# A change to a kernel

A Trainium2 kernel in raw Bass. Each change is traced through the code before it is run; then its result is given, and at the end why.

## The inputs

From the reference program:

~~~python
D_MODEL = 1024
BATCH = 1
SEQ = 2048
DEPTH = 2
DEC_BATCH = 8
DEC_SEQ = 1
PAST_LEN = 16384
PAGE_SIZE = 128
MIX_WIDTH = D_MODEL
GLA_WIDTH = MIX_WIDTH // 2
RET_WIDTH = MIX_WIDTH - GLA_WIDTH
GLA_HEADS = 4
GLA_DV = GLA_WIDTH // GLA_HEADS
GLA_DK = GLA_DV // 2
GLA_RANK = 16
GLA_GATE_TAU = 16.0
RET_HEADS = 4
RET_DV = RET_WIDTH // RET_HEADS
RET_DK = RET_DV // 2
IN_COLS = (2 * GLA_HEADS * GLA_DK + 2 * GLA_WIDTH + GLA_RANK
           + 2 * RET_HEADS * RET_DK + 2 * RET_WIDTH)
CHUNK = 64
ROPE_BASE = 10000.0
EPS = 1e-6
GN_EPS = 1e-5
kernel_name = 'hymba_gla_retnet_hybrid_step'
F32 = jnp.float32
_drawn_inputs = setup_inputs
def setup_inputs(seed: int = 0) -> dict:
    key = jax.random.key(seed)
    ks = jax.random.split(key, 14)
    nrm = jax.random.normal
    return {
        'x_prompt': nrm(ks[0], (BATCH, SEQ, D_MODEL), F32),
        'x_sample': nrm(ks[1], (DEC_BATCH, DEC_SEQ, D_MODEL), F32),
        'state_gla': nrm(ks[2], (DEPTH, DEC_BATCH, GLA_HEADS, GLA_DK, GLA_DV), F32),
        'state_ret': nrm(ks[3], (DEPTH, DEC_BATCH, RET_HEADS, RET_DK, RET_DV), F32),
        'norm_w': 1.0 + 0.05 * nrm(ks[4], (DEPTH, D_MODEL), F32),
        'w_in': nrm(ks[5], (DEPTH, D_MODEL, IN_COLS), F32) * D_MODEL ** -0.5,
        'gla_w2': nrm(ks[6], (DEPTH, GLA_RANK, GLA_HEADS * GLA_DK), F32) * GLA_RANK ** -0.5,
        'gla_b': 0.1 * nrm(ks[7], (DEPTH, GLA_HEADS * GLA_DK), F32),
        'gla_norm_w': 1.0 + 0.05 * nrm(ks[8], (DEPTH, GLA_DV), F32),
        'ret_norm_w': 1.0 + 0.05 * nrm(ks[9], (DEPTH, RET_WIDTH), F32),
        'ret_norm_b': 0.02 * nrm(ks[10], (DEPTH, RET_WIDTH), F32),
        'w_out': nrm(ks[11], (DEPTH, MIX_WIDTH, D_MODEL), F32) * MIX_WIDTH ** -0.5,
        'final_norm_w': 1.0 + 0.05 * nrm(ks[12], (D_MODEL,), F32),
    }
def setup_inputs(seed=0):
    import zlib
    import numpy as np
    out = dict(_drawn_inputs(seed))
    spreads = {}
    factors = {'ret_norm_b': 5.104}
    for name, (base, spread) in spreads.items():
        noise = np.random.default_rng([zlib.crc32(name.encode()), seed]).standard_normal(out[name].shape)
        drawn = base * np.exp(spread * noise) if base else spread * noise
        out[name] = __import__('jax').numpy.asarray(drawn.astype(out[name].dtype))
    for name, factor in factors.items():
        out[name] = (out[name] * factor).astype(out[name].dtype)
    return out
~~~

## The kernel

This version passes the check below. Parts that the changes do not touch are left out, as marked.

~~~python
import itertools
from contextlib import ExitStack
import numpy as np
import concourse.bass as bass
from concourse import mybir
D, SEQ, DEPTH, DECB, PAST = 1024, 2048, 2, 8, 16384
HEADS, DK, DV, RANK = 4, 64, 128, 16
EPS, GN_EPS, TAU, ROPE_BASE = 1e-6, 1e-5, 16.0, 10000.0
TOK = 128
BLK = 512
TPB = BLK // TOK
NBLK = SEQ // BLK
# ... lines 13 to 26 left out
    def __init__(self, sem, per, base=0):
        self.sem, self.per, self.base = sem, per, base
    def at(self, n, k):
        return n * self.per + (self.base + k)
def build(nc, d):
# ... lines 32 to 34 left out
    with ctx:
# ... lines 36 to 50 left out
        y_t = region[:, 0:4096].rearrange("p (t n) -> p t n", t=TPB)
        g_t = region[:, 4096:6144].rearrange("p (h n) -> p h n", h=HEADS)
        o_n = region[:, 6144:8192].rearrange("p (t n) -> p t n", t=TPB)
        yn = region[:, 4096:8192].rearrange("p (t n) -> p t n", t=TPB)
        k_t = region[:, 8192:9216].rearrange("p (i n) -> p i n", i=2)
        rope = sb("rope", [128, 2, BLK])
        ex = sb("ex", [128, 2, 2, BLK])
# ... lines 58 to 81 left out
        yrs = sb("yrs", [128, TPB])
# ... lines 83 to 127 left out
        x_in, nw_in, rope_in, res_in, fin_in = (
            Count(sem(n), k, base) for n, k, base in (("x_in", 64, -64), ("nw_in", 16, 0), ("rope_in", 16, 0), ("res_in", 64, 0), ("fin_in", 16, 0)))
        x_first = [sem(f"x_first{t}") for t in range(TPB)]
        stored = Count(sem("stored"), 64, base=16)
        state_in, state_out, st_saved = sem("state_in"), sem("state_out"), sem("st_saved")
        proj = Count(sem("proj"), 24)
        gate_x, cum_b = Count(sem("gate_x"), 2), Count(sem("cum_b"), 2)
# ... lines 135 to 137 left out
        lr_sb, gate_l, ex_sb, em_sb, ex_one = Count(sem("lr_sb"), 1), Count(sem("gate_l"), 6), Count(sem("ex_sb"), 4), Count(sem("em_sb"), 2), Count(sem("ex_one"), 2)
# ... lines 139 to 144 left out
        mix_sb, y_add, hlo_sb = Count(sem("mix_sb"), 8), Count(sem("y_add"), 8, base=8), Count(sem("hlo_sb"), 8)
        xstat, xn_sb, ystat, yn_sb = Count(sem("xstat"), 4), Count(sem("xn_sb"), 1), Count(sem("ystat"), 4), Count(sem("yn_sb"), 2)
        rstd_o, rstd_x, rstd_y, mlo_sb = Count(sem("rstd_o"), 8), Count(sem("rstd_x"), 1), Count(sem("rstd_y"), 1), Count(sem("mlo_sb"), 8)
        ya_sb, yw_sb = Count(sem("ya_sb"), 2), Count(sem("yw_sb"), 4)
# ... lines 149 to 162 left out
        def load_half(act, n, h):
            act.wait_ge(lo_done, n * 2 * SLOTS + (h + 1))
            cols = GATE // 2 if gate(h) else 512
            layer = min((n + h // (2 * SLOTS)) // NBLK, DEPTH - 1)
            row = layer * SLOTS + h // 2 % SLOTS
            act.dma_start(w_stage[:, h % RING, 0:cols], d["w_slots"][row, :, 512 * (h % 2):512 * (h % 2) + cols]).then_inc(w_loaded[h % RING], 16)
        def split_hi(act, n, h):
# ... lines 170 to 172 left out
            if gate(h):
                src = w_stage[:, h % RING, 0:GATE // 2].rearrange("p (k n) -> p k n", n=RANK)
                nc.scalar.activation(w_gate[:, h % 2 * 4:h % 2 * 4 + 4, 0:RANK], src, ACT.Copy).then_inc(hi_done, 1)
            else:
                c = slice(512 * (h % 2), 512 * (h % 2) + 512)
                nc.scalar.activation(w_hi[:, h // 2 % RING, c], w_stage[:, h % RING, :], ACT.Copy).then_inc(hi_done, 1)
# ... lines 179 to 189 left out
        def blocks(l, body):
            for b in range(NBLK):
                body(l, l * NBLK + b, min(b, 2))
# ... lines 193 to 197 left out
        def tile_stats(vec, buf, t, halves=(0, 1)):
# ... lines 199 to 211 left out
        def next_stats(vec, m, first=False):
# ... lines 213 to 225 left out
        def next_hi(act, m, k):
# ... lines 227 to 230 left out
            nc.scalar.activation(h4, (X if k % 2 == 0 else ATT)[:, :].rearrange("p (t n) -> p t n", t=TPB), ACT.Copy, scale=nw[:, k:k + 1]).then_inc(h_sb.sem, 1)
            act.wait_ge(h_sb.sem, h_sb.at(m, k + 1))
            nc.scalar.activation(h_hi[:, k, :].rearrange("p (t n) -> p t n", t=TPB), h4, ACT.Copy).then_inc(hhi_sb.sem, 1)
# ... lines 234 to 248 left out
        def _(sp):
            def window(n, w):
                sp.wait_ge(slot_used, n * SLOTS + (w + RING))
            def load_next(m, t):
                src = d["x_prompt"] if m < NBLK or m == DEPTH * NBLK else d["acts"]
                if src is d["acts"]:
                    sp.wait_ge(stored.sem, stored.at(m - NBLK + 1, 0))
                c = m % NBLK * BLK + t * TOK
# ... lines 257 to 259 left out
            def store_out(n, t):
                l, b = n // NBLK, n % NBLK
                rows = slice(b * BLK + t * TOK, b * BLK + t * TOK + TOK)
                if l < DEPTH - 1:
                    sp.wait_ge(y_add.sem, y_add.at(n, 4 + t + 1))
                    sp.dma_start(d["acts"][rows, :], y_t[:, t, :]).then_inc(stored.sem, 16)
                else:
                    if t < 2:
                        sp.wait_ge(yn_sb.sem, yn_sb.at(b, t + 1))
                    else:
                        sp.wait_ge(yw_sb.sem, yw_sb.at(b, 2 * t - 2))
                    sp.dma_start(d["y_prompt"][rows, :], yn[:, t, :]).then_inc(stored.sem, 16)
# ... lines 272 to 297 left out
            for n in range(DEPTH * NBLK):
                l, b = n // NBLK, n % NBLK
# ... lines 300 to 302 left out
                for w in range(20):
# ... lines 304 to 314 left out
                    if b == 1:
                        if w == 8:
                            sp.wait_ge(stored.sem, stored.at(n, 0))
# ... lines 318 to 332 left out
                if b == NBLK - 1 and l < DEPTH - 1:
                    sp.wait_ge(gate_x.sem, gate_x.at(n, 2))
                    sp.wait_ge(s_v.sem, s_v.at(l, V_LAST))
                    load_par(l + 1)
                sp.wait_ge(st_ps.sem, st_ps.at(n, 8))
                src = d["x_prompt"] if l == 0 else d["acts"]
                if b == 1:
                    sp.wait_ge(s_v.sem, s_v.at(l, V_SS[1]))
                for t in range(TPB):
                    window(n, 25 + t)
                    sp.dma_start(y_t[:, t, :], src[b * BLK + t * TOK:b * BLK + t * TOK + TOK, :]).then_inc(res_in.sem, 16)
                if b == 0:
                    save_v(l, 1)
                sp.wait_ge(sgla_sb.sem, sgla_sb.at(n, 9))
                if l == DEPTH - 1:
                    sp.dma_start(fin_w, d["fin_w"]).then_inc(fin_in.sem, 16)
                if b == NBLK - 1:
                    sp.wait_ge(sret_sb.sem, sret_sb.at(n, 4))
                    sp.dma_start(d["ret_p"][l, :, :], s_ret[:, :]).then_inc(st_saved, 16)
                    sp.wait_ge(sgla_sb.sem, sgla_sb.at(n, 9))
                    sp.dma_start(d["gla_p"][l, :, :], s_gla[:, :]).then_inc(st_saved, 16)
                if n == (DEPTH - 1) * NBLK + 2:
                    sp.wait_ge(s_v.sem, s_v.at(l, V_LAST))
                    sp.wait_ge(state_out, l * 64 + 64)
                    sp.dma_start(d["y_sample"], ys).then_inc(fin_out, 16)
            for t in range(TPB):
                store_out(DEPTH * NBLK - 1, t)
            sp.wait_ge(x_in.sem, x_in.at(DEPTH * NBLK, 64))
            sp.wait_ge(nw_in.sem, nw_in.at(DEPTH * NBLK, 16))
            sp.wait_ge(fin_out, 16)
            sp.wait_ge(st_saved, 16 * 2 * DEPTH + 32)
            sp.wait_ge(state_out, 16 * 4 * DEPTH)
            sp.wait_ge(stored.sem, stored.at(DEPTH * NBLK, 0))
        @block.gpsimd
        def _(pool):
            pool.memset(half[:, :], -0.5).then_inc(sets, 1)
            pool.memset(spare[:, 31:32], 0.0).then_inc(sets, 1)
            pool.memset(z_u[:, 0:64], 0.0).then_inc(sets, 1)
            pool.memset(lr_s[:, :], 1.0).then_inc(sets, 1)
            pool.memset(a_gla[:, :, :], 0.0).then_inc(sets, 1)
            for c, (s, credit) in enumerate(((lo_done, RING), (slot_used, RING), (stored.sem, 16), (y_add.sem, 8), (st_saved, 32))):
                pool.memset(tmp[:, 0, c:c + 1], 0.0).then_inc(s, credit)
            pool.wait_ge(sets, 5)
            def rsqrt(dst, src, s):
                pool.tensor_tensor(dst, src, half[0:dst.shape[0], 0:dst.shape[-1]], ALU.pow).then_inc(s, 1)
            def final_weight(n, i):
                b, t, c = n % NBLK, 2 + i // 2, slice(512 * (i % 2), 512 * (i % 2) + 512)
                pool.wait_ge(ya_sb.sem, ya_sb.at(b, i // 2 + 1))
                pool.wait_ge(fin_in.sem, fin_in.at(b, 16))
                pool.tensor_tensor(yn[:, t, c], yn[:, t, c], fin_w[:, c], ALU.mult).then_inc(yw_sb.sem, 1)
            pool.wait_ge(xstat.sem, xstat.at(0, 4))
            rsqrt(xrs[:, :], xvar[:, :], rstd_x.sem)
            pool.wait_ge(s_v.sem, s_v.at(0, 4 - 6))
            rsqrt(srs[:, :], svar[:, :], s_p.sem)
            for h in range(2 * AHEAD):
                split_lo(pool, 0, h)
            for l in range(DEPTH):
                def body(l, n, kind):
# ... lines 391 to 398 stand in the diff
                        for g, first in ((0, 10), (1, 22)):
                            t = w - first
                            if 0 <= t < TPB:
                                pool.wait_ge(ostat.sem, ostat.at(n, 3 * (t + 1) if g == 0 else 12 + 4 * (t + 1)))
                                rsqrt(rstd[:, t % 2, :], var[:, t % 2, :], rstd_o.sem)
                        if w == 19:
                            pool.wait_ge(xstat.sem, xstat.at(n + 1, 4))
                            rsqrt(xrs[:, :], xvar[:, :], rstd_x.sem)
                        if w in (19, 20, 21) and kind == 1:
                            pool.wait_ge(s_v.sem, s_v.at(l, V_VAR))
                            c = slice(22 * (w - 19), min(22 * (w - 19) + 22, 64))
                            rsqrt(rs_s[:, c], v_s[:, 0, c], s_p.sem)
                        if 15 <= w < 19:
                                t = w - 15
                                g = 4
                                pool.wait_ge(mhi_sb.sem, mhi_sb.at(n, t + 1))
                                pool.tensor_tensor(m_lo[:, g:g + 4, TOK * t:TOK * t + TOK], tmp[:, t % 2, :].rearrange("p (h n) -> p h n", h=4),
                                                   m_hi[:, g:g + 4, TOK * t:TOK * t + TOK].bitcast(f32), ALU.subtract).then_inc(mlo_sb.sem, 1)
                    if l == DEPTH - 1:
                        pool.wait_ge(ystat.sem, ystat.at(n % NBLK, 4))
                        rsqrt(yrs[:, :], xvar[:, :], rstd_y.sem)
                blocks(l, body)
            for i in range(4):
                final_weight(DEPTH * NBLK - 1, i)
        @block.tensor
        def _(pe):
            pe.wait_ge(const_in, 160)
            for k in range(KT):
                next_transpose(pe, 0, k)
            for l in range(DEPTH):
                def body(l, n, kind):
                    def hT_slot0():
                        pe.wait_ge(hlo_sb.sem, hlo_sb.at(n, 8))
                        if n == 0:
                            sample_transposed(l)
                        if kind == 0:
                            pe.wait_ge(par_in, l * 48 + 48)
                        wait_slot(pe, n, 0)
                        for k in range(KT):
                            r = slice(32 * (k % 4), 32 * (k % 4) + 32)
                            i = pe.matmul(ATT[r, :].rearrange("p (t n) -> p t n", t=TPB), wg[:, k, :], xn[:, :, 128 * k:128 * k + 128], start=(k < 4), stop=(k >= 4))
                        if kind == 0:
                            pe.wait_ge(s_v.sem, s_v.at(l, V_H))
                            for k in range(KT):
                                i = pe.matmul(X[0:16, 256:288], hs[:, k, :], w_gate[:, k, :], start=(k == 0), stop=(k == KT - 1))
                        i.then_inc(slot_used, 1)
                    def sample_transposed(l):
                        pe.wait_ge(s_v.sem, s_v.at(l, 0))
                        for k in range(KT):
                            i = pe.matmul(ST[:, 8 * k:8 * k + 8], xsn[:, 128 * k:128 * k + 128], ident[0:8, 0:8], start=True, stop=True)
                        i.then_inc(xs_t.sem, 1)
                    def unit_slot(u, s):
                        j = 1 + 4 * u + s
                        wait_slot(pe, n, j)
                        r = j % RING
# ... lines 454 to 495 left out
                    def free_sample_bank(u):
                        if u == 1:
                            pe.wait_ge(z_sb.sem, z_sb.at(l, 2))
                        elif u == 2:
                            pe.wait_ge(kn_sb.sem, kn_sb.at(n, 2))
                        elif u == 3:
                            pe.wait_ge(sret_sb.sem, sret_sb.at(n, 4))
                        elif u == 4:
                            pe.wait_ge(z_sb.sem, z_sb.at(l, 5))
                        elif u == 5:
# ... lines 506 to 560 left out
                    def free_bank(u, q):
                        if u == 0:
                            pe.wait_ge(y_add.sem, n * 8 + (4 + q + 1))
                        elif u == 1:
                            pe.wait_ge(q_raw.sem, q_raw.at(n, q + 1)) if q < 2 else pe.wait_ge(k_raw.sem, k_raw.at(n, q - 1))
                        elif u == 2:
                            pe.wait_ge(v_sb.sem, v_sb.at(n, q + 1))
                        elif u == 3:
                            pe.wait_ge(g_silu.sem, g_silu.at(n, q + 1))
                        elif u == 4:
                            pe.wait_ge(qk_gla.sem, qk_gla.at(n, q + 1))
                        elif u == 5:
                            pe.wait_ge(v_sb.sem, v_sb.at(n, 4 + q + 1))
                        elif u == 6:
                            pe.wait_ge(g_silu.sem, g_silu.at(n, 4 + q + 1))
                        else:
                            pe.wait_ge(y_add.sem, y_add.at(n, q + 1))
# ... lines 578 to 640 left out
                    def mixed_t(g, t):
# ... lines 642 to 649 left out
                        elif t < 2:
# ... lines 651 to 655 left out
                            pe.wait_ge(mix_sb.sem, mix_sb.at(n, 4 + t - 1))
                        for h in range(HEADS):
                            i = pe.transpose(dst[:, 128 * h:128 * h + 128], o_n[:, t, 128 * h:128 * h + 128], ident[:, :])
                        i.then_inc(mt_ps.sem, 1)
                    hT_slot0()
                    sample_work(0)
                    for w in range(1, SLOTS):
                        u, s = (w - 1) // 4, (w - 1) % 4
                        if u == 6 and s == 0:
                            pe.wait_ge(mlo_sb.sem, mlo_sb.at(n, 4))
                        unit_slot(u, s)
                        if w == 1:
                            for hf, dst in ((0, ATT), (1, OB)):
                                if hf == 0:
                                    pe.wait_ge(lr_sb.sem, lr_sb.at(n, 1))
                                elif kind == 2:
                                    pe.wait_ge(s_v.sem, s_v.at(l, V_X1))
                                for t2 in range(2):
                                    t = 2 * hf + t2
                                    i = pe.matmul(dst[:, 256 * t2:256 * t2 + 256], lr_t[:, TOK * t:TOK * t + TOK], w2b[:, :], start=True, stop=True)
                                i.then_inc(gate_x.sem, 1)
                        if w == 4:
                            for p, dst in ((0, ATT), (1, OB)):
                                pe.wait_ge(la_sb.sem, la_sb.at(n, 2))
                                for t in range(TPB):
                                    i = pe.matmul(dst[:, TOK * t:TOK * t + TOK], la[:, t, 128 * p:128 * p + 128], cum[:, :], start=True, stop=True)
                                i.then_inc(cum_b.sem, 1)
                        if w in (7, 19):
                            keys_natural(w // 19)
                        for g, first in ((0, 8), (1, 20)):
                            t = w - first
                            if 1 <= t <= TPB:
                                outputs(g, t - 1)
                            if 0 <= t < TPB:
                                scores(g, t)
                            if 1 <= t <= TPB:
                                state_update(g, t - 1)
                        if 13 <= w < 17:
                            mixed_t(0, w - 13)
                        if w in (25, 26):
                            mixed_t(1, 2 * (w - 25))
                            mixed_t(1, 2 * (w - 25) + 1)
                        if 27 <= w < 31:
                            for k in (2 * (w - 27), 2 * (w - 27) + 1):
                                if k == 0:
                                    pe.wait_ge(mix_sb.sem, mix_sb.at(n, 7))
                                if k == 1:
                                    pe.wait_ge(att_sb.sem, att_sb.at(n, 8))
                                    if kind == 0:
                                        pe.wait_ge(vn_sb.sem, vn_sb.at(l, 2))
                                next_transpose(pe, n + 1, k)
                        if w == 31 and n % NBLK == NBLK - 1 and l < DEPTH - 1:
                            pe.wait_ge(mix_sb.sem, mix_sb.at(n, 8))
                            sample_transposed(l + 1)
                        sample_work(w)
# ... lines 711 to 716 stand in the diff
            for h in range(2 * AHEAD):
                split_hi(act, 0, h)
                load_half(act, 0, h + 2)
            for k in range(KT):
                next_hi(act, 0, k)
            for l in range(DEPTH):
                def body(l, n, kind):
                    def z_out(w):
                        u = Z_READ.index(w)
                        if u in (2, 3, 5):
                            act.wait_ge(zt_ps.sem, zt_ps.at(l, {2: 2, 3: 3, 5: 4}[u]))
                        elif u == 0:
                            act.wait_ge(zt_ps.sem, zt_ps.at(l, 1))
                        elif u == 4:
                            act.wait_ge(v_out, l * 32 + 16)
                        act.wait_ge(slot_used, n * SLOTS + (w + RING))
                        dst = z_v if u in (1, 4) else z_u
                        nc.scalar.activation(dst, (ST if Z_BANK[u] == "S" else X)[0:16, :], ACT.Copy).then_inc(z_sb.sem, 1)
                    def sample_work(w):
                        if kind == 1 or kind == 2:
                            return
                        if w == 1:
                            act.wait_ge(slot_used, n * SLOTS + (1 + RING))
                            nc.scalar.activation(z_u[:, 0:64].rearrange("p (a n) -> p a n", a=2)[:, :, 0:RANK], X[0:16, 256:288].rearrange("p (a n) -> p a n", a=2), ACT.Copy).then_inc(z_sb.sem, 1)
                        if w == 2:
                            act.wait_ge(zt_ps.sem, zt_ps.at(l, 1))
                            nc.scalar.activation(lr_s[0:RANK, :], X[0:RANK, 128:136], ACT.Copy)
                            nc.scalar.activation(lr_s[32:32 + RANK, :], X[32:32 + RANK, 128:136], ACT.Copy).then_inc(zt_sb.sem, 1)
                        if w == 3:
                            act.wait_ge(gx_ps.sem, gx_ps.at(l, 1))
                            nc.scalar.activation(gt[:, :], X[:, 144:160], ACT.Abs).then_inc(gl_s.sem, 1)
                            act.wait_ge(gl_s.sem, gl_s.at(l, 1))
                            nc.scalar.activation(gt[:, :], gt[:, :], ACT.Exp, scale=-1.0).then_inc(gl_s.sem, 1)
                            act.wait_ge(gl_s.sem, gl_s.at(l, 2))
                            nc.scalar.activation(gt[:, :], gt[:, :], ACT.Ln, bias=1.0).then_inc(gl_s.sem, 1)
                        if w in (15, 27):
                            act.wait_ge(vn_ps.sem, vn_ps.at(l, 1 + w // 27))
                            nc.scalar.activation(z_v[0:8, :], ATT[0:8, :], ACT.Copy).then_inc(vn_sb.sem, 1)
                        if w in (7, 14, 18, 26):
                            c = (7, 14, 18, 26).index(w)
                            act.wait_ge(zt_ps.sem, zt_ps.at(l, c + 2))
                            nc.scalar.activation(z_t[:, 4 * c:4 * c + 4, :], (X[:, 128:160] if c == 0 else ATT[:, 0:32]).rearrange("p (a b) -> p a b", b=8),
                                                 ACT.Copy).then_inc(zt_sb.sem, 1)
                        if w == 7:
                            act.wait_ge(s_v.sem, s_v.at(l, V_LA))
                            nc.scalar.activation(al[:, :], al[:, :], ACT.Exp, scale=1.0 / TAU).then_inc(al_s.sem, 1)
                        if w == 27:
                            act.wait_ge(zt_sb.sem, zt_sb.at(l, 5))
                            for g in range(2):
                                nc.scalar.activation(sg_s[:, 32 * g:32 * g + 32].rearrange("p (a b) -> p a b", b=8), z_t[:, 4 + 8 * g:8 + 8 * g, :],
                                                     ACT.Tanh, scale=0.5).then_inc(tg_s.sem, 1)
                    for w in range(SLOTS):
                        if w == 1:
# ... lines 770 to 783 stand in the diff
                        if w in (13, 25):
                            g = w // 25
                            if g == 1:
                                act.wait_ge(mix_sb.sem, mix_sb.at(n, 4))
                            for q in range(4):
                                wait_bank(act, n, 2 + 3 * g, q)
                                nc.scalar.activation(g_t[:, q, :], P[q][:, :], ACT.Tanh, scale=0.5).then_inc(g_tanh.sem, 1)
                        if kind == 0 and w in Z_READ:
                            z_out(w)
                        for h in (2 * (w + AHEAD), 2 * (w + AHEAD) + 1):
                            split_hi(act, n, h)
                            load_half(act, n, h + 2)
                        sample_work(w)
                        if w == 2:
                            for hf, src in ((0, ATT), (1, OB)):
                                act.wait_ge(gate_x.sem, gate_x.at(n, hf + 1))
                                nc.scalar.activation(tmp[:, hf, :], src[:, :], ACT.Abs).then_inc(gate_l.sem, 1)
                                act.wait_ge(gate_l.sem, gate_l.at(n, 3 * hf + 1))
                                nc.scalar.activation(tmp[:, hf, :], tmp[:, hf, :], ACT.Exp, scale=-1.0).then_inc(gate_l.sem, 1)
                                act.wait_ge(gate_l.sem, gate_l.at(n, 3 * hf + 2))
                                nc.scalar.activation(tmp[:, hf, :], tmp[:, hf, :], ACT.Ln, bias=1.0).then_inc(gate_l.sem, 1)
# ... lines 805 to 810 stand in the diff
                            for p in range(2):
                                act.wait_ge(ex_sb.sem, ex_sb.at(n, 2 * p + 2))
                                nc.scalar.activation(ex[:, p, :, MID:BLK:TOK], half[:, 0:2 * TPB].rearrange("p (a b) -> p a b", a=2), ACT.Exp, scale=0.0).then_inc(ex_one.sem, 1)
# ... lines 814 to 819 stand in the diff
                                o4 = o_n[:, t, :].rearrange("p (i h n) -> p i h n", i=2, h=2)
                                for hh in range(2):
                                    i = nc.scalar.activation(o4[:, :, hh, :], OUT[hh].rearrange("p (i n) -> p i n", i=2), ACT.Copy)
                                i.then_inc(o_sb.sem, 1)
                        if 14 <= w < 18:
                            t = w - 14
                            act.wait_ge(mt_ps.sem, mt_ps.at(n, t + 1))
                            if t >= 2:
                                act.wait_ge(mlo_sb.sem, mlo_sb.at(n, t - 1))
                            for h in range(HEADS):
                                i = nc.scalar.activation(tmp[:, t % 2, 128 * h:128 * h + 128], X[:, 128 * h:128 * h + 128], ACT.Identity,
                                                         scale=parh[:, 1 + h:2 + h], bias=parh[:, 5 + h:6 + h])
                            i.then_inc(m_aff.sem, 1)
                        if 15 <= w < 19:
                            t = w - 15
                            act.wait_ge(mix_sb.sem, mix_sb.at(n, t + 1))
                            nc.scalar.activation(m_hi[:, 4:8, TOK * t:TOK * t + TOK], tmp[:, t % 2, :].rearrange("p (h n) -> p h n", h=4), ACT.Copy).then_inc(mhi_sb.sem, 1)
# ... lines 837 to 848 stand in the diff
        def _(vec):
            next_stats(vec, 0, first=True)
            vec.wait_ge(const_in, 160)
            vec.wait_ge(sets, 5)
            def step(i):
                i.then_inc(s_v.sem, 1)
            def sample_stats(l, k):
                for s in range(2):
                    i = vec.bn_stats(sbn[:, 6 * s:6 * s + 6], xs[:, 512 * s:512 * s + 512])
                step(i)
                vec.wait_ge(s_v.sem, s_v.at(l, k + 1))
                apart()
                step(vec.bn_aggr(sagg[:, :], sbn[:, :]))
                vec.wait_ge(s_v.sem, s_v.at(l, k + 2))
                step(vec.tensor_tensor(smsq[:, :], sagg[:, 0:1], sagg[:, 0:1], ALU.mult))
                vec.wait_ge(s_v.sem, s_v.at(l, k + 3))
                step(vec.scalar_tensor_tensor(svar[:, :], smsq[:, :], EPS, sagg[:, 1:2], ALU.add, ALU.add))
            def sample_norm(l, first):
                if first:
                    vec.wait_ge(s_p.sem, s_p.at(l, 0))
                    step(vec.tensor_scalar(xsn[:, :], xs[:, :], srs[:, :], None, ALU.mult))
                    step(vec.memset(spare[:, 30:31], 0.0))
                else:
                    vec.wait_ge(s_p.sem, s_p.at(l, 4))
                    vec.wait_ge(v_out, l * 32 + 32)
                    vec.wait_ge(state_out, l * 64 + 64)
                    step(vec.tensor_scalar(xsn[:, :], xs[:, :], srs[:, :], None, ALU.mult))
                    if l < DEPTH - 1:
                        step(vec.memset(spare[:, 30:31], 0.0))
                        return
                    vec.wait_ge(fin_in.sem, fin_in.at(2, 16))
                    step(vec.scalar_tensor_tensor(ys[:, :], xs[:, :], srs[:, :], fin_w[0:8, :], ALU.mult, ALU.mult))
            vec.tensor_scalar(gmask[:, :], rmask[:, 0:TOK], 0.0, None, ALU.is_gt)
            vec.tensor_copy(ms[:, :, 8:32], spare[:, 31:32].unsqueeze(2).to_broadcast([128, KT, 24]))
            sample_stats(0, -6)
            next_norm(vec, 0)
            sample_norm(0, True)
            for k in range(KT):
                next_lo(vec, 0, k)
            for l in range(DEPTH):
                def body(l, n, kind):
                    def done(k):
                        vec.wait_ge(s_v.sem, s_v.at(l, k))
                    def sample_start(l):
                        vec.wait_ge(par_in, l * 48 + 48)
                        vec.wait_ge(xs_t.sem, xs_t.at(l, 1))
                        hs_v = hs_f[:, :].rearrange("p (k b) -> p k b", b=8)
                        step(vec.tensor_tensor(hs_v, ST[:, 0:64].rearrange("p (k b) -> p k b", b=8),
                                               par[:, 0:8].unsqueeze(2).to_broadcast([128, 8, 8]), ALU.mult))
                        vec.wait_ge(s_v.sem, s_v.at(l, 1))
                        step(vec.tensor_copy(hs[:, :, 0:8], hs_v))
                        vec.wait_ge(s_v.sem, s_v.at(l, 2))
                        step(vec.tensor_tensor(hs[:, :, 8:16], hs_v, hs[:, :, 0:8].bitcast(f32), ALU.subtract))
                        vec.tensor_scalar(parh[:, :], par[:, 8:17], 0.5, None, ALU.mult)
                    def clear_states():
                        vec.wait_ge(st_saved, l * 32 + 32)
# ... lines 905 to 1002 left out
                    def sample_work(w):
# ... lines 1004 to 1028 left out
                        if n % NBLK == 2 and w == 8:
# ... lines 1030 to 1069 left out
                                i = vec.tensor_scalar(s_mid[:, c], s_gla[:, c], cc[:, p, t:t + 1], None, ALU.mult)
                            else:
                                i = vec.tensor_scalar(s_gla[:, c], s_gla[:, c], ex[:, p, 0, BLK - 1:BLK], None, ALU.mult)
                        i.then_inc(sgla_sb.sem, 1)
                    def stats(g, t):
                        z, base = t % 2, 3 * t if g == 0 else 12 + 4 * t
                        vec.wait_ge(o_sb.sem, o_sb.at(n, 4 * g + t + 1))
                        for h in range(HEADS):
                            i = vec.bn_stats(bns[:, z, h, :], o_n[:, t, 128 * h:128 * h + 128])
                        i.then_inc(ostat.sem, 1)
                        vec.wait_ge(ostat.sem, ostat.at(n, base + 1))
                        apart()
                        for h in range(HEADS):
                            i = vec.bn_aggr(agg[:, z, h, :], bns[:, z, h, :])
                        i.then_inc(ostat.sem, 1)
                        vec.wait_ge(ostat.sem, ostat.at(n, base + 2))
                        if g == 0:
                            vec.tensor_scalar(var[:, z, :], agg[:, z, :, 1], GN_EPS, None, ALU.add).then_inc(ostat.sem, 1)
                        else:
                            vec.tensor_tensor(msq[:, z, :], agg[:, z, :, 0], agg[:, z, :, 0], ALU.mult).then_inc(ostat.sem, 1)
                            vec.wait_ge(ostat.sem, ostat.at(n, base + 3))
                            vec.scalar_tensor_tensor(var[:, z, :], msq[:, z, :], EPS, agg[:, z, :, 1], ALU.add, ALU.add).then_inc(ostat.sem, 1)
                    def norm(g, t):
                        z = t % 2
                        vec.wait_ge(rstd_o.sem, rstd_o.at(n, 4 * g + t + 1))
                        for h in range(HEADS):
                            oh = o_n[:, t, 128 * h:128 * h + 128]
                            if g == 0:
                                i = vec.tensor_scalar(oh, oh, agg[:, z, h, 0:1], rstd[:, z, h:h + 1], ALU.subtract, ALU.mult)
                            else:
                                i = vec.tensor_scalar(oh, oh, rstd[:, z, h:h + 1], None, ALU.mult)
                        i.then_inc(normed.sem, 1)
                    def silu(g):
                        for q in range(4):
                            vec.wait_ge(g_tanh.sem, g_tanh.at(n, 4 * g + q + 1))
                            vec.scalar_tensor_tensor(g_t[:, q, :], g_t[:, q, :], 1.0, P[q][:, :], ALU.add, ALU.mult).then_inc(g_silu.sem, 1)
                    def mixed(g, t):
                        gate = g_t[:, :, TOK * t:TOK * t + TOK]
                        dst = tmp[:, t % 2, :].rearrange("p (h n) -> p h n", h=HEADS)
                        if g == 0:
                            vec.wait_ge(m_aff.sem, m_aff.at(n, t + 1))
                            if t == 0:
                                vec.wait_ge(g_silu.sem, g_silu.at(n, 4))
                            vec.tensor_tensor(dst, dst, gate, ALU.mult).then_inc(mix_sb.sem, 1)
                        else:
                            vec.wait_ge(mt_ps.sem, mt_ps.at(n, 4 + t + 1))
                            if t == 0:
                                vec.wait_ge(g_silu.sem, g_silu.at(n, 8))
                            vec.wait_ge(mlo_sb.sem, mlo_sb.at(n, 4 + t - 1 if t >= 2 else 4))
                            src = (X if t % 2 == 0 else ST)[:, :].rearrange("p (h n) -> p h n", h=HEADS)
                            vec.scalar_tensor_tensor(dst, src, parh[:, 0:1], gate, ALU.mult, ALU.mult).then_inc(mix_sb.sem, 1)
                            tile = slice(TOK * t, TOK * t + TOK)
                            vec.wait_ge(mix_sb.sem, mix_sb.at(n, 4 + t + 1))
                            vec.tensor_copy(m_hi[:, 0:4, tile], dst).then_inc(mhi_sb.sem, 1)
                            vec.wait_ge(mhi_sb.sem, mhi_sb.at(n, 4 + t + 1))
                            vec.tensor_tensor(m_lo[:, 0:4, tile], dst, m_hi[:, 0:4, tile].bitcast(f32), ALU.subtract).then_inc(mlo_sb.sem, 1)
# ... lines 1126 to 1133 stand in the diff
                        vec.wait_ge(la_sb.sem, la_sb.at(n, 2))
                        c = 0
                        for i_ in (2, 3, 0, 1):
                            buf = q_t[:, i_, :] if i_ < 2 else k_t[:, i_ - 2, :]
                            if i_ < 2:
                                vec.wait_ge(q_raw.sem, q_raw.at(n, i_ + 1))
                            else:
                                vec.wait_ge(k_raw.sem, k_raw.at(n, i_ - 1))
                            if c > 0:
                                vec.wait_ge(rope_st.sem, rope_st.at(n, c))
                            apart()
                            vec.stream_shuffle(r_tmp[:, :], buf, [(p + 16) % 32 for p in range(32)]).then_inc(rope_st.sem, 1)
                            vec.wait_ge(rope_st.sem, rope_st.at(n, c + 1))
                            vec.tensor_tensor(buf, buf, rope[:, 0, :], ALU.mult).then_inc(rope_st.sem, 1)
                            vec.wait_ge(rope_st.sem, rope_st.at(n, c + 2))
                            vec.tensor_tensor(r_tmp[:, :], r_tmp[:, :], rope[:, 1, :], ALU.mult).then_inc(rope_st.sem, 1)
                            vec.wait_ge(rope_st.sem, rope_st.at(n, c + 3))
                            vec.tensor_tensor(buf, buf, r_tmp[:, :], ALU.add).then_inc(rope_st.sem, 1)
                            c += 4
                    if n == 0:
                        sample_start(l)
                    for w in range(1, SLOTS):
                        if kind == 0 and w == 2:
                            clear_states()
                        if w in (3, 4):
                            hf = w - 3
                            vec.wait_ge(gate_l.sem, gate_l.at(n, 3 * hf + 3))
                            vec.scalar_tensor_tensor(la[:, 2 * hf:2 * hf + 2, :].rearrange("p a n -> p (a n)"), (ATT, OB)[hf][:, :], 0.0, tmp[:, hf, :],
                                                     ALU.min, ALU.subtract).then_inc(la_sb.sem, 1)
                        if w == 5:
                            rotate()
                        if w == 8:
                            vec.wait_ge(ex_one.sem, ex_one.at(n, 2))
                            vec.wait_ge(em_sb.sem, em_sb.at(n, 2))
                            for p in range(2):
                                i = vec.tensor_tensor(cc[:, p, 0:TPB - 1], ex[:, p, 0, TOK - 1:BLK - TOK:TOK], em[:, 1:TPB, p, 0], ALU.mult)
                            i.then_inc(cc_sb.sem, 1)
                            for p in range(2):
                                c = slice(128 * p, 128 * p + 128)
                                i = vec.tensor_scalar(s_mid[:, c], s_gla[:, c], em[:, 0, p, 0:1], None, ALU.mult)
                            i.then_inc(sgla_sb.sem, 1)
                        if w == 13:
                            silu(0)
                        if w == 17:
                            for p in range(2):
                                wait_bank(vec, n, 3, p)
                                vec.scalar_tensor_tensor(q_t[:, p, :], P[p][:, :], DK ** -0.5, ex[:, p, 0, :], ALU.mult, ALU.mult).then_inc(qk_gla.sem, 1)
                            for p in range(2):
                                wait_bank(vec, n, 3, 2 + p)
                                vec.tensor_tensor(k_t[:, p, :], P[2 + p][:, :], ex[:, p, 1, :], ALU.mult).then_inc(qk_gla.sem, 1)
                        if w == 25:
                            silu(1)
                        if w in (8, 20):
                            keys(w // 20)
                        if w == 20 and kind == 1:
                            sample_variance()
# ... lines 1190 to 1210 left out
                        if w == 29:
                            for q in range(4):
                                vec.wait_ge(res_in.sem, res_in.at(n, 64))
                                wait_bank(vec, n, 6, q)
                                vec.tensor_tensor(y_t[:, q, 0:512], P[q][:, :], y_t[:, q, 0:512], ALU.add).then_inc(y_add.sem, 1)
# ... lines 1216 to 1218 left out
                        if w == 30 and l == DEPTH - 1:
                            vec.wait_ge(y_add.sem, y_add.at(n, 4))
                            for t in range(TPB):
                                tile_stats(vec, y_t, t, (0,))
                        sample_work(w)
                    if n % NBLK == NBLK - 1 and l < DEPTH - 1:
                        sample_start(l + 1)
                    for q in range(4):
                        wait_bank(vec, n, 7, q)
                        vec.tensor_tensor(y_t[:, q, 512:1024], P[q][:, :], y_t[:, q, 512:1024], ALU.add).then_inc(y_add.sem, 1)
                        if q > 0 and l == DEPTH - 1:
                            vec.wait_ge(y_add.sem, y_add.at(n, 4 + q))
                            tile_stats(vec, y_t, q - 1, (1,))
                    if kind == 1:
                        sample_residual(1)
                    if l == DEPTH - 1:
                        vec.wait_ge(y_add.sem, y_add.at(n, 8))
                        tile_stats(vec, y_t, TPB - 1, (1,)).then_inc(ystat.sem, 1)
                        mean_square(vec, ystat, n % NBLK)
                        vec.wait_ge(rstd_y.sem, rstd_y.at(n % NBLK, 1))
                        vec.wait_ge(fin_in.sem, fin_in.at(n % NBLK, 16))
                        for t in range(2):
                            vec.scalar_tensor_tensor(yn[:, t, :], y_t[:, t, :], yrs[:, t:t + 1], fin_w[:, :], ALU.mult, ALU.mult).then_inc(yn_sb.sem, 1)
                    if n % NBLK == 2:
                        sample_norm(l, False)
                blocks(l, body)
def rotary_tables():
# ... lines 1246 to 1257 left out
    out = np.stack([tab.reshape(128, NBLK, BLK).transpose(1, 0, 2) for tab in (cos, sin)], axis=2).astype(np.float32)
# ... lines 1259 to 1267 left out
def kernel(x_prompt, x_sample, state_gla, state_ret, norm_w, w_in, gla_w2, gla_b,
# ... lines 1269 to 1295 left out
    nw_all = np.stack([par[min(m // NBLK, DEPTH - 1), :, 0:8] for m in range(DEPTH * NBLK + 1)])
# ... lines 1297 to 1347 left out
~~~

## The check

Each version is built for the chip and then run in the instruction-level simulator with its race detector on. The run must end, and the outputs must be finite and agree with the reference within bounds. A version can fail by a data race, a semaphore race, a deadlock, NaN or inf, wrong values, a read of memory that it has not written, or a refusal by the build. The simulator fills memory that was never written with NaN and refuses most reads of bytes that still belong to an earlier tile. The race detector takes semaphore waits and drains, with what follows from them, as order. Queue order serves between TensorE's matmuls and transposes, except in the row-tile case below; on another engine it does not order a compute instruction's write after an earlier compute instruction's read, whatever the distance. It also counts as data races, when nothing orders them, two engines on one PSUM bank and 32-partition quadrant, reads included; two matmuls from different row tiles of one tiling mode into one bank and quadrant; and two Pool instructions in which different Q7 cores both read or both write the same 16 partitions, the cores being counted from each operand's start partition. A wait on an engine's compute instruction covers its earlier compute instructions. Most reads of SBUF or PSUM bytes last written under another tensor's name are refused, padding included.

## Change 1, to the kernel above

~~~diff
--- before.py
+++ after.py
@@ -391,8 +391,8 @@
                     for w in range(SLOTS):
                         split_lo(pool, n, 2 * (w + AHEAD))
                         split_lo(pool, n, 2 * (w + AHEAD) + 1)
-                        if w < 4 and n > NBLK * (DEPTH - 1):
-                            final_weight(n - 1, w)
+                        if 2 <= w < 6 and n > NBLK * (DEPTH - 1):
+                            final_weight(n - 1, w - 2)
                         if w == 9 and n % NBLK == 2:
                             pool.wait_ge(s_v.sem, s_v.at(l, V_NV))
                             rsqrt(srs[:, :], svar[:, :], s_p.sem)
@@ -711,6 +711,11 @@
                 blocks(l, body)
         @block.scalar
         def _(act):
+            def final_scale(n):
+                act.wait_ge(y_add.sem, y_add.at(n, 8))
+                act.wait_ge(rstd_y.sem, rstd_y.at(n % NBLK, 1))
+                for t in (2, 3):
+                    nc.scalar.activation(yn[:, t, :], y_t[:, t, :], ACT.Copy, scale=yrs[:, t:t + 1]).then_inc(ya_sb.sem, 1)
             act.wait_ge(sets, 5)
             load_half(act, 0, 0)
             load_half(act, 0, 1)
@@ -770,14 +775,16 @@
                             act.wait_ge(slot_used, n * SLOTS + (1 + RING))
                             act.wait_ge(const_in, 160)
                             nc.scalar.activation(lr_t, ATT[:, :], ACT.Identity, bias=bias_row[:, :]).then_inc(lr_sb.sem, 1)
+                            if n > NBLK * (DEPTH - 1):
+                                final_scale(n - 1)
                         if w == 5:
                             for q in range(2):
-                                if q == 0:
-                                    act.wait_ge(stored.sem, stored.at(n, 0))
                                 wait_bank(act, n, 0, 2 + q)
                                 nc.scalar.activation(k_t[:, q, :], P[2 + q][:, :], ACT.Copy).then_inc(k_raw.sem, 1)
                         if w in (9, 21):
                             g = w // 21
+                            if g == 0 and n <= NBLK * (DEPTH - 1):
+                                act.wait_ge(stored.sem, stored.at(n, 0))
                             for q in range(4):
                                 wait_bank(act, n, 1 + 3 * g, q)
                                 nc.scalar.activation(v_n[:, q, :], P[q][:, :], ACT.Copy).then_inc(v_sb.sem, 1)
@@ -805,6 +812,8 @@
                         if w == 6:
                             for p, src in ((0, ATT), (1, OB)):
                                 act.wait_ge(cum_b.sem, cum_b.at(n, p + 1))
+                                if p == 0 and n > NBLK * (DEPTH - 1):
+                                    act.wait_ge(yw_sb.sem, yw_sb.at((n - 1) % NBLK, 4))
                                 for sgn in range(2):
                                     nc.scalar.activation(ex[:, p, sgn, :], src[:, :], ACT.Exp, scale=1.0 - 2.0 * sgn).then_inc(ex_sb.sem, 1)
                                 nc.scalar.activation(em[:, :, p, 0], src[:, MID:BLK:TOK], ACT.Exp).then_inc(em_sb.sem, 1)
@@ -814,6 +823,8 @@
                         for g, first in ((0, 10), (1, 22)):
                             t = w - first
                             if 0 <= t < TPB:
+                                if g == 0 and t == 0 and n > NBLK * (DEPTH - 1):
+                                    act.wait_ge(stored.sem, stored.at(n, 0))
                                 act.wait_ge(o_ps.sem, o_ps.at(n, 4 * g + t + 1))
                                 if t < TPB - 1:
                                     act.wait_ge(att_sb.sem, att_sb.at(n, 4 * g + t + 2))
@@ -837,12 +848,8 @@
                         if 28 <= w < 32:
                             next_hi(act, n + 1, 2 * (w - 28))
                             next_hi(act, n + 1, 2 * (w - 28) + 1)
-                    if l == DEPTH - 1:
-                        act.wait_ge(y_add.sem, y_add.at(n, 8))
-                        act.wait_ge(rstd_y.sem, rstd_y.at(n % NBLK, 1))
-                        for t in (2, 3):
-                            nc.scalar.activation(yn[:, t, :], y_t[:, t, :], ACT.Copy, scale=yrs[:, t:t + 1]).then_inc(ya_sb.sem, 1)
                 blocks(l, body)
+            final_scale(DEPTH * NBLK - 1)
             for h in (2 * (SLOTS + AHEAD), 2 * (SLOTS + AHEAD) + 1):
                 act.wait_ge(w_loaded[h % RING], (DEPTH * NBLK - 1) * (2 * SLOTS // RING * 16) + (h // RING + 1) * 16)
         @block.vector
@@ -1126,8 +1133,10 @@
                     def rotate():
                         for p in range(2):
                             wait_bank(vec, n, 0, p)
-                            if p == 0:
+                            if p == 0 and n <= NBLK * (DEPTH - 1):
                                 vec.wait_ge(stored.sem, stored.at(n, 0))
+                            elif p == 0:
+                                vec.wait_ge(yn_sb.sem, yn_sb.at((n - 1) % NBLK, 2))
                             q4 = [a.rearrange("p (t n) -> p t n", t=TPB) for a in (q_t[:, p, :], P[p][:, :])]
                             vec.tensor_tensor(q4[0], q4[1], qdec[:, p, :].unsqueeze(1).to_broadcast([128, TPB, TOK]), ALU.mult).then_inc(q_raw.sem, 1)
                         vec.wait_ge(rope_in.sem, rope_in.at(n, 16))
~~~

### Trace

1. Hunks in order.
 - Pool: `final_weight(n - 1, i)` moves from w 0..3 to w 2..5 (yn t=2,3, fin_w, ya_sb, yw_sb).
 - ACT: new `final_scale(n)` reads y_t t=2,3 and yrs, writes yn t=2,3, increments ya_sb.
 - ACT w=1: calls `final_scale(n - 1)` for n=5..7. ACT w=5 loses its `stored` wait. ACT w=9 gains it for n<=4.
 - ACT w=6: new wait on yw_sb before `ex`.
 - ACT w=10: new `stored` wait for n>4, before o_n.
 - ACT body end: the old scale block goes; `final_scale(7)` follows the loops.
 - Vector `rotate`: the `stored` wait stays for n<=4 and becomes `yn_sb.at((n - 1) % NBLK, 2)` for n>4.

2. Layout. y_t is region 0:4096, g_t 4096:6144, o_n 6144:8192 and yn 4096:8192. So yn t=0,1 is g_t and yn t=2,3 is o_n. k_t is 8192:9216, outside both. The definitions of q_t, v_n, r_tmp and fin_w are left out. For n<=4 the preceding block belongs to layer 0 and stores y_t; for n=5..7 the preceding block stores yn. The threshold n > 4 matches `l < DEPTH - 1` in `store_out`: n=4 follows n=3, which stored y_t.

3. Counts. For n=5, `final_scale(4)` waits y_add.at(4,8)=4*8+16=48 with 8 as credit, which is all five blocks' 40 increments. It waits rstd_y.at(0,1)=1, then raises ya_sb to 2. Pool with i=0,1 waits for 1, with i=2,3 for 2, and yw_sb reaches 4 at w=5. ACT w=6 waits yw_sb.at(0,4)=4. For n=6 they are 56, 2, 4 and 8; for n=7, 64, 3, 6 and 12. After the loops `final_scale(7)` waits 72 and rstd_y 4, and raises ya_sb to 8; Pool's last calls bring yw_sb to 16. One producer engine each, so no foreign increment meets these waits.

4. Is the moved read of y_t and yrs still of block n-1? yrs is next written at the end of Pool's body n, after `ystat` of block n, which needs vector work far past ACT w=1. y_t receives the residual DMA only after `st_ps.at(n, 8)`, also far later. Both reads precede their overwriters.

5. Can q_t or another vector target inside y_t t=2,3 be written while ACT still reads it? Vector at w=3 executes `vec.wait_ge(gate_l.sem, gate_l.at(n, 3 * hf + 3))`; those increments come from ACT at w=2, after `final_scale` at w=1. A wait on an engine's compute instruction covers its earlier compute instructions, so when `rotate` runs at w=5 all ACT reads of y_t are ordered before it. Vector's own reads for yn t=0,1 are closed by the new wait on yn_sb 2(b+1), which also covers the earlier tile statistics.

6. v_n at ACT w=9 for n>4 has no `stored` wait. If v_n lies in y_t, its conflicts include ACT's own reads in `final_scale` and vector's reads of y_t. ACT queue order does not serve as write-after-read order here. The w=6 wait on yw_sb does: Pool's last product waited for ya_sb 2(b+1), after both ACT scales. Vector's reads are covered through cum_b, since PE waited la_sb from vector w=3,4. No DMA reads y_t in these blocks.

7. Why does `ex` need yw_sb? SP loads fin_w after `sgla_sb.at(n, 9)`, the last use of ex, which suggests they share bytes; the definition is left out. The fin_w readers are Pool (closed by yw_sb 4), vector's yn products and the n=6 sample norm (closed by la_sb to cum_b). The wait stands at p==0 before the first ex write, so either half is protected. For n=4 there is no earlier fin_w read.

8. k_t at w=5 without `stored`. No store reads 8192:9216. Former PE readers of k_t are behind `wait_bank(act, n, 0, 2 + q)`, which needs block n's unit-0 matmuls; PE completes matmuls in order per the Trainium skill's TensorE page. PE's unit 0 also waits `y_add.sem, n * 8 + (4 + q + 1)`, covering vector's work on k_t in block n-1. This holds for layer 0 as well.

9. yn against block n's writers. o_n is first written by ACT at w=10, right after the new `stored.at(n, 0)`=n*64+16, reachable only when all stores through block n-1 landed (16 credit). g_t is written at ACT w=13, later. Vector `stats` follows o_sb, so it inherits the wait. Vector between w=5 and w=9 no longer waits for stores when n>4: does any target there sit in g_t or o_n? r_tmp and the keys output are among the candidates. The five printed views give none; the deciding lines are left out.

10. `final_scale` writes yn t=2,3 later than before. PE transposes of o_n in n-1 (w=25,26) precede the slots whose y_add is awaited, so these reads are over.

11. Cycle? ACT w=1 of block n waits rstd_y of n-1: Pool supplies it at the end of body n-1, after vector's eight y_add, which need PE slot 32 of n-1. Those weights were split while ACT and Pool ran ahead in n-1, since each w splits slot w+AHEAD. Next, `yw_sb`: ACT w=6 needs Pool w=5, whose `split_lo` uses halves split and loaded by ACT in iteration w=5 or earlier; the ACT split line stands above the w=6 block. Pool w=2..5 needs ya_sb from ACT w=1, which needs no Pool work of w>=2.

12. SP may be held in `store_out` t=3 until yw_sb 4. Would that starve something needed to get there? Weights go by `act.dma_start`, not by SP. Rope is SP's load, yet `rotate` issues both q_raw before `rope_in`, and PE unit 1 needs only q_raw and k_raw. So Pool w=5 is reachable. SP itself waits `stored.at(n, 0)` at w=8 for b==1, so the stores are queued before that point, and ACT w=10 can be met. The exact SP lines of the stores are left out.

13. Operands: the moved Copy activation with a [128,1] SBUF scale is the same instruction, legal on ACT. No buffer is added, and Pool touches only SBUF.

14. Weighing. The riskiest new access is vector's `rotate` and following writes against ACT's later read of y_t t=2,3, closed by the gate_l waits at w=3,4; next is v_n after ACT's own reads, closed by yw_sb at w=6. What remains is an unseen alias of a vector scratch with yn, for which no printed line speaks. The forecast is that the version passes.

Verdict before the run: it passes the check (chance of passing: 82 in 100).

### Result

The version passed the check. It also gave the right result on a Trainium2 chip.

## Why change 1 passed

A near version failed with a data race:

~~~text
RaceCondition: Single-core race (core 0)
WRITE(ex) without proper synchronization with prior op READ(ex) which is Pool instruction #438, but this WRITE is only synchronized with Pool instructions through #436.
Prior Instruction I-1299 :  PL TensorTensor wait:S[fin_in]>=16 out=[dt.float32@region_set+7168:[[9216, 128], [1, 512]]] in=[dt.float32@region_set+7168:[[9216, 128], [1, 512]], dt.float32@ex_set:[[2048, 128], [1, 512]]] op=AluOpType.mult  update:S[yw_sb]++1
Current Instruction I-14006 : ACT Activation wait:S[cum_b]>=11 out=[dt.float32@ex_set:[[2048, 128], [1, 512]]] in=[dt.float32@bank4_set:[[512, 128], [1, 512]], 0, 1, 0] func=ActivationFunctionType.Exp  update:S[ex_sb]++1
~~~

From that version to this one:

~~~diff
--- before.py
+++ after.py
@@ -392,6 +392,6 @@
                         split_lo(pool, n, 2 * (w + AHEAD))
                         split_lo(pool, n, 2 * (w + AHEAD) + 1)
-                        if 4 <= w < 8 and n > NBLK * (DEPTH - 1):
-                            final_weight(n - 1, w - 4)
+                        if 2 <= w < 6 and n > NBLK * (DEPTH - 1):
+                            final_weight(n - 1, w - 2)
                         if w == 9 and n % NBLK == 2:
                             pool.wait_ge(s_v.sem, s_v.at(l, V_NV))
@@ -776,4 +776,6 @@
                             act.wait_ge(const_in, 160)
                             nc.scalar.activation(lr_t, ATT[:, :], ACT.Identity, bias=bias_row[:, :]).then_inc(lr_sb.sem, 1)
+                            if n > NBLK * (DEPTH - 1):
+                                final_scale(n - 1)
                         if w == 5:
                             for q in range(2):
@@ -800,6 +802,4 @@
                             load_half(act, n, h + 2)
                         sample_work(w)
-                        if w == 3 and n > NBLK * (DEPTH - 1):
-                            final_scale(n - 1)
                         if w == 2:
                             for hf, src in ((0, ATT), (1, OB)):
@@ -813,4 +813,6 @@
                             for p, src in ((0, ATT), (1, OB)):
                                 act.wait_ge(cum_b.sem, cum_b.at(n, p + 1))
+                                if p == 0 and n > NBLK * (DEPTH - 1):
+                                    act.wait_ge(yw_sb.sem, yw_sb.at((n - 1) % NBLK, 4))
                                 for sgn in range(2):
                                     nc.scalar.activation(ex[:, p, sgn, :], src[:, :], ACT.Exp, scale=1.0 - 2.0 * sgn).then_inc(ex_sb.sem, 1)
~~~

The place most exposed is `ex`. The message shows the Pool multiply reading its second operand from `ex_set`, so `fin_w` shares bytes with `ex`. In the kernel before the change, ACT waited `stored.at(n, 0)` at w=5. SP's stores of yn t=2,3 wait on `yw_sb`, so every Pool read of `fin_w` was over before the Exp at w=6. The change moves that wait to w=10 for n > 4. Its place is taken by `act.wait_ge(yw_sb.sem, yw_sb.at((n - 1) % NBLK, 4))`, ahead of the first Exp.

The near version lacks that line and runs `final_weight` at w 4 to 7. Its ACT write waits `cum_b` >= 11, which is n=5, p=0. The Pool read has output at region+7168, which is yn t=3, first half, so i=2 of block 4, issued at w=6. The message finds ACT ordered with Pool only through #436, not #438. `cum_b` follows no `yw_sb` increment. Moving the calls to w=1 and w 2 to 5 shifts the work earlier; the `yw_sb` wait orders every Pool read of `fin_w` before the Exp directly. Whether the earlier placement alone would pass is not run. The rule, a write ordered after another engine's earlier read, comes from the stated check and the message.

The trace in hindsight. Step 7 decided it: it asked why `ex` needs `yw_sb` and found the wait ahead of the first Exp. Its sharing of `fin_w` with `ex` was a guess from SP's load order; the message confirms it. Step 14 leaves this access out of its riskiest two.

Step 12 is false where it says "PE unit 1 needs only q_raw and k_raw": `unit_slot` also calls `wait_slot(pe, n, j)`. Its conclusion stands, since weights come by `act.dma_start`. Step 3 is loose where it says "One producer engine each": Pool gives `y_add` its credit of 8 at the start, and vector gives the rest. Its counts include that credit, so they stand.

The recounted 48, 56, 64 and 72 for `y_add`, and 4, 8, 12, 16 for `yw_sb`, hold. Steps 5, 6, 9, 11 and 12 lean on left-out lines (q_t, v_n, scratch addresses, `split_lo`, SP's stores). The pass settles the race and deadlock doubts there for the simulator; the chip run gave the right result.

To carry over. When a wait on a DMA store is moved later, list the other engines' reads it also covered indirectly, such as a weight sharing bytes with a scratch buffer, and find the semaphore wait, direct or through other engines, that now stands before each overwrite.
